# AdaLN transformer layer with differential and sparse attention and gated FFN

A Trainium2 kernel in Tile, and a series of changes to it. Each change is traced through the code, then its result is given.

The kernel computes one layer for 256 tokens, held as two tiles of 128, with projection weights streamed by SP into `raw` and split by ScalarE and VectorE into F32R halves `whi` and `wlo`. `mm3` multiplies activation halves with weight halves in three TensorE products that accumulate in PSUM banks. The input projection runs over five groups of k blocks, attention jobs interleave with its last group, and `w_o`, gate, up and down projections follow. Modulation vectors come from `ada` units that are loaded up to `AHEAD` units early and stepped between weight blocks. The framework orders reads and writes of each tile, and tiles that share a tag hand slots on in the order of their first writes; `keep_in_program_order` pins chosen instructions.

## The inputs

The reference program's inputs, by name, type and shape:

~~~text
x: float32 [1, 256, 2048]
c: float32 [1, 2048]
positions: int32 [1, 256]
w_ada: float32 [1, 2048, 12288]
b_ada: float32 [1, 12288]
g_attn_pre: float32 [1, 2048]
g_attn_post: float32 [1, 2048]
g_ffn_pre: float32 [1, 2048]
g_ffn_post: float32 [1, 2048]
w_in: float32 [1, 2048, 5456]
lambda_q1: float32 [1, 64]
lambda_k1: float32 [1, 64]
lambda_q2: float32 [1, 64]
lambda_k2: float32 [1, 64]
g_diff_sub: float32 [1, 128]
w_o: float32 [1, 2048, 2048]
w_gate: float32 [1, 2048, 5632]
w_up: float32 [1, 2048, 5632]
w_down: float32 [1, 5632, 2048]
~~~

## The kernel

This version passes the check below.

~~~python
import math
from contextlib import ExitStack
import numpy as np
import concourse.bacc as _bacc
import concourse.bass as bass
import concourse.tile as tile
from concourse import mybir
from concourse.bass_utils import run_bass_kernel_spmd as _run
from concourse.masks import make_identity
from concourse._compat import with_exitstack
F32 = mybir.dt.float32
F32R = mybir.dt.float32r
I32 = mybir.dt.int32
BF16 = mybir.dt.bfloat16
AF = mybir.ActivationFunctionType
ALU = mybir.AluOpType
AX = mybir.AxisListType
PSUM = bass.MemoryType.PSUM
P = 128
S = 256
T = 2
D = 2048
KT = D // P
NPROJ = 5456
DFF = 5632
EPS = 1e-6
NEG = -(2.0 ** 100)
TOPK = min(256, S // 4)
C_DQ, C_DK, C_DV, C_SQ, C_SK, C_SV, C_IQ, C_IK, C_IW = (
    0, 1024, 2048, 3072, 4096, 4224, 4352, 5376, 5440)
LAM_INIT = 0.8 - 0.6 * math.exp(-0.3 * 0)
IDX_SCALE = (16 ** -0.5) * (64 ** -0.5)
INV_FREQ = [float(np.float32(500000.0 ** (-(2 * i) / 32.0))) for i in range(16)]
TWO_PI = 2.0 * math.pi
GROUPS = (1, 1, 2, 4, 8)
GA_DVE = (2, 3)
F_DVE = (2,)
A_DVE = ()
X_AT = (512, 1024, 2048)
PIN = True
RATE = (1, 1, 1, 2)
ATT = 1
FRATE = 2
RAW = 6
WB = 3
AHEAD = 3
GF_EVERY = 2
NSPLIT = 2
NCOLS = 113
CW1 = 6.28125
CW2 = 0.0019350051879882812
CW3 = TWO_PI - CW1 - CW2
class Packed:
    def __init__(self, flat):
        self.flat, self.at, self.loads = flat, 0, []
    def take(self, k0, nk, c0, n):
        a, self.at = self.at, self.at + P * nk * n
        self.loads.append((a, k0, nk, c0, n))
        return self.flat[a:self.at].rearrange("(p k n) -> p k n", k=nk, n=n)
    def lay_out(self, w):
        o = np.empty(w.size, w.dtype)
        assert self.at == w.size
        for a, k0, nk, c0, n in self.loads:
            v = w[k0 * P:(k0 + nk) * P, c0:c0 + n].reshape(nk, P, n)
            o[a:a + P * nk * n] = v.transpose(1, 0, 2).reshape(-1)
        return o
@with_exitstack
def layer(ctx, tc, x, vecs, positions, w_ada, b_ada, g_attn_post, g_ffn_post, w_in, lambda_q1,
          lambda_k1, lambda_q2, lambda_k2, w_o, w_gate, w_up, w_down, out):
    nc = tc.nc
    PE, DVE, ACT, POOL, SP = nc.tensor, nc.vector, nc.scalar, nc.gpsimd, nc.sync
    uid = [0]
    def nm(s):
        uid[0] += 1
        return f"{s}{uid[0]}"
    const = ctx.enter_context(tc.tile_pool(name="const", bufs=1))
    wp = ctx.enter_context(tc.tile_pool(name="wp", bufs=1))
    big = ctx.enter_context(tc.tile_pool(name="big", bufs=1))
    mmp = ctx.enter_context(tc.tile_pool(name="mmp", bufs=4, space=PSUM))
    trp = ctx.enter_context(tc.tile_pool(name="trp", bufs=3, space=PSUM))
    adp = ctx.enter_context(tc.tile_pool(name="adp", bufs=1, space=PSUM))
    def mm_bank():
        return mmp.tile([P, 512], F32, tag="mm", name=nm("mm"))
    def tr_bank():
        return trp.tile([P, 512], F32, tag="tr", name=nm("tr"))
    def ct(shape, name, dt=F32):
        return const.tile(shape, dt, tag=name, name=name)
    ident = ct([P, P], "ident")
    make_identity(nc, ident)
    ones = ct([P, P], "ones")
    POOL.memset(ones, 1.0)
    nhalf = ct([P, 8], "nhalf")
    POOL.memset(nhalf, -0.5)
    M = ct([P, 384], "mask")
    POOL.memset(M, 0.0)
    for c0 in (0, 256):
        POOL.affine_select(out=M[:, c0:c0 + P], in_=M[:, c0:c0 + P], pattern=[[-1, P]],
                           compare_op=ALU.is_ge, fill=NEG, base=0, channel_multiplier=1)
    warm = ct([P, 1], "warm")
    ACT.activation(warm, nhalf[:, 0:1], AF.Silu)
    sel = ct([P, 2], "sel")
    for i in range(2):
        DVE.tensor_reduce(sel[:, i:i + 1], ident[:, i::32], axis=AX.X, op=ALU.add)
    cols = ct([P, NCOLS], "cols")
    SP.dma_start(cols, vecs)
    pos_i = ct([P, T], "pos_i", I32)
    ACT.dma_start(pos_i, positions[0].rearrange("(t p) -> p t", p=P))
    class Halves:
        def __init__(self, name, nk):
            self.parts = [big.tile([P, nk, S], F32R, tag=f"big{i}", name=nm(name)) for i in range(2)]
        def __getitem__(self, at):
            return self.parts[at[1]][(at[0],) + at[2:]]
    xs = big.tile([P, T, D], F32, tag="big0", name="xs")
    xT = big.tile([P, KT, S], F32, tag="big1", name="xT")
    xd = x[0].rearrange("(t p) d -> p t d", p=P)
    for t in range(T):
        SP.dma_start(xs[:, t], xd[:, t])
    gA, bA, gF, bF = cols[:, 16:32], cols[:, 32:64], cols[:, 64:80], cols[:, 80:112]
    csil = ct([P, KT], "csil")
    ACT.activation(csil, cols[:, 0:16], AF.Silu)
    c33 = ct([P, KT, 33], "c33")
    POOL.memset(c33, 0.0)
    DVE.tensor_copy(c33[:, :, 1], csil)
    def rstd(o, ss, n, width, eng=DVE):
        t_ = const.tile([P, n], F32, tag=f"rs{n}", name=nm("rs"), bufs=2)
        eng.tensor_scalar(t_, ss, 1.0 / width, EPS, op0=ALU.mult, op1=ALU.add)
        POOL.tensor_tensor(o, t_, nhalf[:, :n], op=ALU.pow)
    def wload(rows, k0, nk, c0, n, more=None, pin=False):
        raw = wp.tile([P, 2048], F32, tag="raw", name=nm("raw"), bufs=RAW)
        rv = raw[:, :nk * n].rearrange("p (k n) -> p k n", n=n)
        SP.dma_start(rv, rows.take(k0, nk, c0, n))
        parts = {}
        for a in range(0, nk, 2):
            m = min(2, nk - a)
            step = min(n, 1024 // m)
            for b in range(0, n, step):
                w = min(step, n - b)
                if more is not None and a + m == nk:
                    hi = more.tile([P, 1024], F32R, tag="xhi", name=nm("xhi"))
                    lo = more.tile([P, 1024], F32R, tag="xlo", name=nm("xlo"))
                else:
                    hi = wp.tile([P, 1024], F32R, tag="whi", name=nm("whi"), bufs=WB)
                    lo = wp.tile([P, 1024], F32R, tag="wlo", name=nm("wlo"), bufs=WB)
                hv = hi[:, :m * w].rearrange("p (k n) -> p k n", n=w)
                lv = lo[:, :m * w].rearrange("p (k n) -> p k n", n=w)
                src = rv[:, a:a + m, b:b + w]
                made = [ACT.activation(hv, src, AF.Copy),
                        DVE.tensor_tensor(lv, src, hv.bitcast(F32), op=ALU.subtract)]
                if pin:
                    for i in made:
                        tc.keep_in_program_order(i)
                for i in range(m):
                    for q in range(0, w, 512):
                        e = min(q + 512, w)
                        parts[k0 + a + i, (b + q) // 512] = (hv[:, i, q:e], lv[:, i, q:e])
        return parts
    def mm3(ps, L, lk, t, whi, wlo, start, stop, pin=False):
        hi, lo = L[:, 0, lk, t * P:(t + 1) * P], L[:, 1, lk, t * P:(t + 1) * P]
        i = PE.matmul(ps, lhsT=hi, rhs=whi, start=start, stop=False)
        if pin:
            tc.keep_in_program_order(i)
        PE.matmul(ps, lhsT=hi, rhs=wlo, start=False, stop=False)
        PE.matmul(ps, lhsT=lo, rhs=whi, start=False, stop=stop)
    modA = ct([P, 2, KT], "modA")
    modF = ct([P, 2, KT], "modF")
    units, loaded, used, after = [], [0], [0], []
    def ada_block(col0s, n, on_pe, finish, brow=None):
        st = {}
        kk = 2048 // n
        nu = KT // kk
        nb = len(col0s)
        def new_acc(b):
            st["acc", b] = wp.tile([P, 512], F32, tag="aacc", name=nm("aacc"), bufs=2)
        def load(b, u):
            if u == 0 and brow is not None and (b == 0 or not on_pe):
                new_acc(b)
                if not on_pe:
                    POOL.memset(st["acc", b], 0.0)
                SP.dma_start(st["acc", b][0:1], brow)
            raw = wp.tile([P, 2048], F32, tag="raw", name=nm("raw"), bufs=RAW)
            st[b, u] = raw.rearrange("p (k n) -> p k n", n=n)
            SP.dma_start(st[b, u], w_ada.take(u * kk, kk, col0s[b], n))
        def use(b, u):
            if u == 0 and b == 0 and on_pe:
                st["ps"] = adp.tile([P, 512], F32, tag="ad", name=nm("ad"))
            if u == 0 and brow is None and not on_pe:
                new_acc(b)
            for i in range(kk):
                k = u * kk + i
                w = st[b, u][:, i, :]
                if on_pe:
                    j = k % 4
                    extra = brow is not None and j == 0
                    PE.matmul(st["ps"][32 * j:32 * j + 32, :n], lhsT=c33[:, k, 1 - b:33 - b], rhs=w,
                              start=(b == 0 and k < 4), stop=(b == nb - 1 and k >= 12 and not extra),
                              tile_position=(0, 32 * j))
                    continue
                acc = st["acc", b][:, :n]
                if k == 0 and brow is None:
                    DVE.tensor_scalar(acc, w, csil[:, 0:1], None, op0=ALU.mult)
                else:
                    DVE.scalar_tensor_tensor(acc, w, csil[:, k:k + 1], acc, op0=ALU.mult, op1=ALU.add)
            if u == nu - 1 and b == nb - 1:
                if on_pe:
                    if brow is None:
                        new_acc(0)
                    acc = st["acc", 0]
                    if brow is not None:
                        PE.matmul(st["ps"][0:32, :n], lhsT=ident[0:1, 0:32], rhs=acc[0:1, :n],
                                  start=False, stop=True, tile_position=(0, 0))
                    ACT.activation(acc[:, :n], st["ps"][:, :n], AF.Copy)
                    after.append(lambda: finish([acc]))
                else:
                    after.append(lambda: finish([st["acc", b] for b in range(nb)]))
        for b in range(nb):
            for u in range(nu):
                units.append((lambda b=b, u=u: load(b, u), lambda b=b, u=u: use(b, u)))
    def ada_loads():
        while loaded[0] < min(len(units), used[0] + AHEAD):
            units[loaded[0]][0]()
            loaded[0] += 1
    def ada_finish():
        while after:
            after.pop(0)()
    def ada_step(n=1):
        for _ in range(n):
            ada_finish()
            ada_loads()
            if used[0] < len(units):
                units[used[0]][1]()
                used[0] += 1
        ada_loads()
    def ada_until(n):
        if used[0] < n:
            ada_step(n - used[0])
        ada_finish()
    def ada_cols(dst, chunk, bcol, g, col, n, on_pe):
        m, k0 = n // P, col // P
        def finish(accs):
            ps = tr_bank()
            for i in range(m):
                if len(accs) == 1:
                    PE.matmul(ps[:, 2 * i:2 * i + 2], lhsT=accs[0][:, i * P:(i + 1) * P], rhs=sel,
                              start=True, stop=True)
                else:
                    for b in range(2):
                        PE.matmul(ps[:, 2 * i + b:2 * i + b + 1], lhsT=accs[b][:, i * P:(i + 1) * P],
                                  rhs=ones[:, 0:1], start=True, stop=True)
            d = dst[:, :, k0:k0 + m]
            DVE.tensor_tensor(d, ps[:, :2 * m].rearrange("p (m b) -> p b m", b=2),
                              bcol.rearrange("p (b k) -> p b k", b=2)[:, :, k0:k0 + m], op=ALU.add)
            DVE.scalar_tensor_tensor(d[:, 1], d[:, 1], 1.0, g[:, k0:k0 + m], op0=ALU.add, op1=ALU.mult)
        ada_block([chunk * D + col, (chunk + 1) * D + col], n, on_pe, finish)
    def ada_gate(G, chunk, col, on_pe):
        c0 = chunk * D + col
        def finish(accs):
            ps = tr_bank()
            PE.matmul(ps, lhsT=ones, rhs=accs[0], start=True, stop=True)
            DVE.tensor_tensor(G[:, col:col + 512], ps, G[:, col:col + 512], op=ALU.mult)
        ada_block([c0], 512, on_pe, finish, b_ada[0:1, c0:c0 + 512])
    ssx = ct([P, T], "ssx")
    rx = ct([P, T], "rx")
    for t in range(T):
        ACT.activation(xT[:, 8 * t:8 * t + 8], xs[:, t].rearrange("p (k q) -> p k q", q=S), AF.Square, accum_out=ssx[:, t:t + 1])
    rstd(rx, ssx, T, D)
    msx = ct([P, T], "msx")
    DVE.tensor_scalar(msx, ssx, 1.0 / D, EPS, op0=ALU.mult, op1=ALU.add)
    st3 = ct([P, T, 3, 5], "st3")
    POOL.memset(st3, 0.0)
    POOL.memset(st3[:, :, 0, 4:5], EPS)
    def x_tiles(k0):
        for t in range(T):
            xc = xs[:, t, k0 * P:(k0 + 4) * P]
            DVE.tensor_scalar(xc, xc, rx[:, t:t + 1], None, op0=ALU.mult)
            tr = tr_bank()
            for i in range(4):
                PE.transpose(tr[:, i * P:(i + 1) * P], xs[:, t, (k0 + i) * P:(k0 + i + 1) * P], ident)
            ACT.activation(xT[:, k0:k0 + 4, t * P:(t + 1) * P],
                           tr.rearrange("p (k q) -> p k q", k=4), AF.Copy)
    x_tiles(0)
    def make_h(H, src, mod, k, qs=slice(0, S), lk=None, on_act=True):
        lk = k if lk is None else lk
        n = qs.stop - qs.start
        hf = wp.tile([P, S], F32, tag="hf", name=nm("hf"), bufs=2)
        hi, lo = H[:, 0, lk, qs], H[:, 1, lk, qs]
        if on_act:
            ACT.activation(hf[:, :n], src, AF.Identity, bias=mod[:, 0, k:k + 1], scale=mod[:, 1, k:k + 1])
            ACT.activation(hi, hf[:, :n], AF.Copy)
        else:
            ACT.activation(hi, src, AF.Identity, bias=mod[:, 0, k:k + 1], scale=mod[:, 1, k:k + 1])
            DVE.tensor_scalar(hf[:, :n], src, mod[:, 1, k:k + 1], mod[:, 0, k:k + 1],
                              op0=ALU.mult, op1=ALU.add)
        DVE.tensor_tensor(lo, hf[:, :n], hi.bitcast(F32), op=ALU.subtract)
    ph1 = ExitStack()
    pp = ph1.enter_context(tc.tile_pool(name="pp", bufs=1))
    PR = pp.tile([P, T, NPROJ], F32, tag="PR", name="PR")
    Hs = {}
    def group_h(gi, k0, nk):
        if gi % 2:
            H = big.tile([P, 2, max(GROUPS[1::2]), S], F32R, tag="big0", name=nm("h"))
        else:
            H = pp.tile([P, 2, max(GROUPS[0::2]), S], F32R, tag="h0", name=nm("h"))
        for k in range(nk):
            make_h(H, xT[:, k0 + k, :], modA, k0 + k, lk=k)
        Hs[gi] = H
    lam_t = ct([P, 2], "lam_t")
    nlam = ct([P, 1], "nlam")
    def rope(t, c0, heads, d):
        rot = d // 4
        f = rot // 2
        n = heads * rot
        xv = PR[:, t, c0:c0 + heads * d].rearrange("p (h d) -> p h d", d=d)[:, :, :rot] \
            .rearrange("p h (s f) -> p h s f", s=2)
        cst, snt = (cs8, sn8) if f == 8 else (cs, sn)
        m1 = pp.tile([P, P], F32, tag="rp1", name=nm("rp1"), bufs=1)
        m2 = pp.tile([P, P], F32, tag="rp2", name=nm("rp2"), bufs=1)
        v1 = m1[:, :n].rearrange("p (h s f) -> p h s f", s=2, f=f)
        v2 = m2[:, :n].rearrange("p (h s f) -> p h s f", s=2, f=f)
        DVE.tensor_tensor(v1, xv, cst[:, t, None, None, :].to_broadcast([P, heads, 2, f]), op=ALU.mult)
        for s in range(2):
            DVE.tensor_tensor(v2[:, :, s, :], xv[:, :, 1 - s, :],
                               snt[:, t, s, None, :].to_broadcast([P, heads, f]), op=ALU.mult)
        DVE.tensor_tensor(xv, v1, v2, op=ALU.add)
    score = pp.tile([P, 384], F32, tag="score", name="score")
    nsel = pp.tile([P, 384], F32, tag="nsel", name="nsel")
    iwS = pp.tile([P, T, 16], F32, tag="iwS", name="iwS")
    ikT = pp.tile([P, S], F32, tag="ikT", name="ikT")
    skT = pp.tile([P, S], F32, tag="skT", name="skT")
    SEG = (slice(0, 128), slice(128, 384))
    acc_started = [False]
    def idx_keys():
        ik2 = pp.tile([P, T, 2, 64], F32, tag="on", name="ik2", bufs=2)
        tr = tr_bank()
        for t in range(T):
            src = PR[:, t, C_IK:C_IK + 64]
            DVE.tensor_copy(ik2[:, t], src[:, None, :].to_broadcast([P, 2, 64]))
            DVE.tensor_scalar(iwS[:, t], PR[:, t, C_IW:C_IW + 16], IDX_SCALE, None, op0=ALU.mult)
            PE.transpose(tr[:, t * P:(t + 1) * P], ik2[:, t].rearrange("p a b -> p (a b)"), ident)
        DVE.tensor_copy(ikT, tr[:, :S])
    def to_T(dst_cols):
        tr = tr_bank()
        for i, (t, c0) in enumerate(dst_cols):
            PE.transpose(tr[:, i * P:(i + 1) * P], PR[:, t, c0:c0 + P], ident)
        n = len(dst_cols) * P
        o = pp.tile([P, 512], F32, tag="qT", name=nm("qT"), bufs=2)
        ACT.activation(o[:, :n], tr[:, :n], AF.Copy)
        return o
    def idx_pairs(p0):
        st = {}
        def s0():
            st["q"] = to_T([(0, C_IQ + p0 * P), (1, C_IQ + p0 * P),
                            (0, C_IQ + (p0 + 1) * P), (1, C_IQ + (p0 + 1) * P)])
        def pair(j):
            sc = [tr_bank() for _ in range(2)]
            for t in range(T):
                for i in range(2):
                    r = slice(64 * i, 64 * i + 64)
                    PE.matmul(sc[i][:, SEG[t]], lhsT=st["q"][r, (2 * j + t) * P:(2 * j + t + 1) * P],
                              rhs=ikT[r, :P * (t + 1)], start=True, stop=True)
            for i in range(2):
                rl = pp.tile([P, 384], F32, tag="pT", name=nm("rl"), bufs=2)
                ACT.activation(rl, sc[i][:, :384], AF.Relu)
                h = 2 * (p0 + j) + i
                for t in range(T):
                    w = iwS[:, t, h:h + 1]
                    if not acc_started[0]:
                        DVE.tensor_scalar(score[:, SEG[t]], rl[:, SEG[t]], w, None, op0=ALU.mult)
                    else:
                        DVE.scalar_tensor_tensor(score[:, SEG[t]], rl[:, SEG[t]], w,
                                                 score[:, SEG[t]], op0=ALU.mult, op1=ALU.add)
                acc_started[0] = True
        return [s0, lambda: pair(0), lambda: pair(1)]
    jobs, newjobs, active = [], [], []
    def attn_step(admit=1):
        for _ in range(admit):
            if jobs:
                active.append(jobs.pop(0))
        for j in list(active):
            j.pop(0)()
            if not j:
                active.remove(j)
    def top_k():
        m8 = pp.tile([P, T, 8], F32, tag="m8", name="m8")
        def head():
            tr = tr_bank()
            for t in range(T):
                PE.transpose(tr[:, t * P:(t + 1) * P], PR[:, t, C_SK:C_SK + P], ident)
            DVE.tensor_copy(skT, tr[:, :S])
            DVE.tensor_tensor(score, score, M, op=ALU.add)
        def rounds(r0):
            for r in range(r0, r0 + 2):
                for t in range(T):
                    src = (score if r == 0 else nsel)[:, SEG[t]]
                    DVE.max(m8[:, t], src)
                    DVE.match_replace(nsel[:, SEG[t]], m8[:, t], src, NEG)
        def tail():
            DVE.tensor_tensor(nsel, nsel, score, op=ALU.is_equal)
            DVE.tensor_scalar(nsel, nsel, NEG, None, op0=ALU.mult)
        return [head] + [lambda r=r: rounds(r) for r in range(0, TOPK // 8, 2)] + [tail]
    mixT = [None]
    mixed = set()
    def scores(mms):
        sc = [tr_bank() for _ in range(2)]
        for t in range(T):
            for i in range(2):
                l, r = mms(i, t)
                PE.matmul(sc[i][:, SEG[t]], lhsT=l, rhs=r, start=True, stop=True)
        return sc
    def softmax_parts(sc, mask, scale):
        s = pp.tile([P, 2, 384], F32, tag="sc", name=nm("s"), bufs=2)
        mn = pp.tile([P, 2, T], F32, tag="mx", name=nm("mx"), bufs=2)
        l = pp.tile([P, 2, T], F32, tag="l", name=nm("l"), bufs=2)
        for i in range(2):
            for t in range(T):
                DVE.tensor_tensor_reduce(out=s[:, i, SEG[t]], in0=sc[i][:, SEG[t]], in1=mask[:, SEG[t]],
                                         scale=-scale, scalar=2.0 ** 120, op0=ALU.add, op1=ALU.min,
                                         accum_out=mn[:, i, t:t + 1])
            for t in range(T):
                ACT.activation(s[:, i, SEG[t]], s[:, i, SEG[t]], AF.Exp, scale=-1.0,
                               bias=mn[:, i, t:t + 1], accum_out=l[:, i, t:t + 1])
        return s, l
    def p_T(s2d):
        tr = tr_bank()
        for i in range(3):
            PE.transpose(tr[:, i * P:(i + 1) * P], s2d[:, i * P:(i + 1) * P], ident)
        o = pp.tile([P, 384], F32, tag="pT", name=nm("pT"), bufs=2)
        ACT.activation(o, tr[:, :384], AF.Copy)
        return o
    def dsa_pair(j):
        mt = mixT[0]
        c0 = C_SQ + 2 * j * P
        st = {}
        def s0():
            st["q"] = to_T([(0, c0), (1, c0), (0, c0 + P), (1, c0 + P)])
        def s1():
            qT = st["q"]
            sc = scores(lambda i, t: (qT[:, (2 * i + t) * P:(2 * i + t + 1) * P], skT[:, :P * (t + 1)]))
            st["s"], st["l"] = softmax_parts(sc, nsel, 128 ** -0.5)
        def s2():
            s, l = st["s"], st["l"]
            DVE.reciprocal(l, l)
            for i in range(2):
                for t in range(T):
                    ACT.activation(s[:, i, SEG[t]], s[:, i, SEG[t]], AF.Copy, scale=l[:, i, t:t + 1])
            st["p"] = [p_T(s[:, i]) for i in range(2)]
        def s3():
            o = tr_bank()
            v0, v1 = PR[:, 0, C_SV:C_SV + P], PR[:, 1, C_SV:C_SV + P]
            for i in range(2):
                pT, b = st["p"][i], 256 * i
                PE.matmul(o[:, b:b + P], lhsT=v0, rhs=pT[:, 0:128], start=True, stop=True)
                PE.matmul(o[:, b + P:b + 256], lhsT=v0, rhs=pT[:, 128:256], start=True, stop=False)
                PE.matmul(o[:, b + P:b + 256], lhsT=v1, rhs=pT[:, 256:384], start=False, stop=True)
            k = 8 + 2 * j
            ov = o.rearrange("p (k q) -> p k q", k=2)
            ACT.activation(mt[:, 0, k:k + 2, :], ov, AF.Copy)
            DVE.tensor_tensor(mt[:, 1, k:k + 2, :], ov, mt[:, 0, k:k + 2, :].bitcast(F32),
                              op=ALU.subtract)
            mixed.update((k, k + 1))
        return [s0, s1, s2, s3]
    def diff_head(h):
        mt = mixT[0]
        cq, ck, cv = C_DQ + h * P, C_DK + h * P, C_DV + h * P
        st = {}
        def s0():
            st["qk"] = to_T([(0, cq), (1, cq), (0, ck), (1, ck)])
        def s1():
            qk = st["qk"]
            sc = scores(lambda i, t: (qk[64 * i:64 * i + 64, t * P:(t + 1) * P],
                                      qk[64 * i:64 * i + 64, 256:256 + P * (t + 1)]))
            st["s"], st["l"] = softmax_parts(sc, M, 64 ** -0.5)
        def s2():
            s, l = st["s"], st["l"]
            rl = st["rl"] = pp.tile([P, 2, T], F32, tag="rcp", name=nm("rcp"), bufs=4)
            DVE.reciprocal(rl, l)
            w = pp.tile([P, T], F32, tag="w", name=nm("w"), bufs=2)
            DVE.scalar_tensor_tensor(w, l[:, 0, :], nlam, rl[:, 1, :], op0=ALU.mult, op1=ALU.mult)
            for t in range(T):
                DVE.scalar_tensor_tensor(s[:, 0, SEG[t]], s[:, 1, SEG[t]], w[:, t:t + 1],
                                         s[:, 0, SEG[t]], op0=ALU.mult, op1=ALU.add)
            st["a"] = p_T(s[:, 0])
        def s3():
            aT, rl = st["a"], st["rl"]
            v0, v1 = PR[:, 0, cv:cv + P], PR[:, 1, cv:cv + P]
            o = tr_bank()
            PE.matmul(o[:, 0:P], lhsT=aT[:, 0:128], rhs=v0, start=True, stop=True)
            PE.matmul(o[:, P:256], lhsT=aT[:, 128:256], rhs=v0, start=True, stop=False)
            PE.matmul(o[:, P:256], lhsT=aT[:, 256:384], rhs=v1, start=False, stop=True)
            on = st["on"] = pp.tile([P, T, P], F32, tag="on", name=nm("on"), bufs=2)
            ss = pp.tile([P, T], F32, tag="ss", name=nm("ss"), bufs=2)
            for t in range(T):
                ACT.activation(on[:, t], o[:, t * P:(t + 1) * P], AF.Square, scale=rl[:, 0, t:t + 1],
                               accum_out=ss[:, t:t + 1])
            rs = pp.tile([P, T], F32, tag="rsd", name=nm("rsd"), bufs=2)
            rstd(rs, ss, T, P)
            POOL.tensor_tensor(rs, rs, rl[:, 0, :], op=ALU.mult)
            for t in range(T):
                ACT.activation(on[:, t], o[:, t * P:(t + 1) * P], AF.Copy, scale=rs[:, t:t + 1])
        def s4():
            tr = tr_bank()
            for t in range(T):
                PE.transpose(tr[:, t * P:(t + 1) * P], st["on"][:, t], ident)
            ACT.activation(mt[:, 0, h, :], tr[:, :S], AF.Copy, scale=g08)
            DVE.scalar_tensor_tensor(mt[:, 1, h, :], tr[:, :S], g08, mt[:, 0, h, :].bitcast(F32),
                                     op0=ALU.mult, op1=ALU.subtract)
            mixed.add(h)
        return [s0, s1, s2, s3, s4]
    Ga = big.tile([P, D], F32, tag="Ga", name="Ga")
    def attend(ci):
        c0 = ci * 512
        for t in range(T):
            if ci == 10:
                rope(t, C_IQ + 12 * 64, 5, 64)
            elif ci == 9:
                rope(t, C_IQ + 4 * 64, 8, 64)
            elif ci == 8:
                rope(t, C_IQ, 4, 64)
                rope(t, C_SK, 1, 128)
            elif ci in (6, 7):
                rope(t, c0, 4, 128)
            elif ci < 4:
                rope(t, c0, 8, 64)
        if ci == 10:
            idx_keys()
            newjobs.append(idx_pairs(6))
        elif ci == 9:
            newjobs.extend([idx_pairs(2), idx_pairs(4)])
        elif ci == 8:
            newjobs.extend([idx_pairs(0), top_k()])
        elif ci in (6, 7):
            newjobs.extend([dsa_pair(2 * (ci - 6) + j) for j in range(2)])
        elif ci in (2, 3):
            newjobs.extend([diff_head(4 * (ci - 2) + j) for j in range(4)])
    g08 = ct([P, 1], "g08")
    DVE.tensor_scalar(g08, cols[:, 112:113], 1.0 - LAM_INIT, None, op0=ALU.mult)
    invf = ct([P, 16], "invf")
    for i in range(16):
        POOL.memset(invf[:, i:i + 1], INV_FREQ[i])
    posf = ct([P, T], "posf")
    DVE.tensor_copy(posf, pos_i)
    ang = ct([P, T, 16], "ang")
    for t in range(T):
        DVE.tensor_scalar(ang[:, t], invf, posf[:, t:t + 1], None, op0=ALU.mult)
    turn_i = ct([P, T, 16], "turn_i", I32)
    turn = ct([P, T, 16], "turn")
    DVE.tensor_scalar(turn, ang, 1.0 / TWO_PI, None, op0=ALU.mult)
    DVE.tensor_copy(turn_i, turn)
    DVE.tensor_copy(turn, turn_i)
    for cw in (CW1, CW2, CW3):
        DVE.scalar_tensor_tensor(ang, turn, -cw, ang, op0=ALU.mult, op1=ALU.add)
    for sgn in (1.0, -1.0):
        DVE.tensor_scalar(turn, ang, sgn * math.pi, sgn * -TWO_PI,
                          op0=ALU.is_gt if sgn > 0 else ALU.is_lt, op1=ALU.mult)
        DVE.tensor_tensor(ang, ang, turn, op=ALU.add)
    DVE.tensor_scalar(ang, ang, 3.1415925, -3.1415925, op0=ALU.min, op1=ALU.max)
    sn = ct([P, T, 2, 16], "sn")
    cs = ct([P, T, 16], "cs")
    ACT.activation(sn[:, :, 1, :], ang, AF.Sin)
    ACT.activation(cs, ang, AF.Sin, scale=0.5)
    DVE.tensor_scalar(sn[:, :, 0, :], sn[:, :, 1, :], -1.0, None, op0=ALU.mult)
    DVE.tensor_tensor(cs, cs, cs, op=ALU.mult)
    DVE.tensor_scalar(cs, cs, -2.0, 1.0, op0=ALU.mult, op1=ALU.add)
    sn8 = ct([P, T, 2, 8], "sn8")
    cs8 = ct([P, T, 8], "cs8")
    DVE.tensor_copy(sn8.rearrange("p t s f -> p (t s) f"),
                    sn.rearrange("p t s f -> p (t s) f")[:, :, ::2])
    DVE.tensor_copy(cs8, cs[:, :, ::2])
    sizes = GROUPS
    need, k0 = [], 0
    for gi, nk in enumerate(sizes):
        k = k0
        while k < k0 + nk:
            w = next(w for w in (4, 2, 1) if w <= k0 + nk - k)
            ada_cols(modA, 0, bA, gA, k * P, w * P, k not in A_DVE)
            k += w
        need.append(len(units))
        k0 += nk
    order = (0, 2, 4, 10, 9, 8, 1, 3, 5, 6, 7)
    while used[0] < need[0]:
        units[used[0]][0]()
        units[used[0]][1]()
        used[0] += 1
    loaded[0] = used[0]
    ada_finish()
    group_h(0, 0, sizes[0])
    for b in range(4):
        ada_gate(Ga, 2, b * 512, b not in GA_DVE)
    need_ga = len(units)
    for b in range(4):
        ada_cols(modF, 3, bF, gF, b * 512, 512, b not in F_DVE)
        if b == 1:
            need_f1 = len(units)
    need_f2 = len(units)
    k0 = 0
    for gi, nk in enumerate(sizes):
        first, last = gi == 0, gi == len(sizes) - 1
        if last:
            mixT[0] = Halves("mixT", KT)
            tc.keep_in_program_order(SP.dma_start(Ga, g_attn_post[0].partition_broadcast(P)))
        if gi == 2:
            lamv = wp.tile([P, 4, 64], F32, tag="hf", name="lamv", bufs=2)
            for i, lv in enumerate((lambda_q1, lambda_k1, lambda_q2, lambda_k2)):
                tc.keep_in_program_order(SP.dma_start(lamv[:, i, :], lv[0].partition_broadcast(P)))
        if gi == 3:
            for i in range(2):
                DVE.tensor_tensor(lamv[:, 2 * i], lamv[:, 2 * i], lamv[:, 2 * i + 1], op=ALU.mult)
                DVE.tensor_reduce(lam_t[:, i:i + 1], lamv[:, 2 * i], axis=AX.X, op=ALU.add)
            ACT.activation(lam_t, lam_t, AF.Exp)
            DVE.scalar_tensor_tensor(nlam, lam_t[:, 1:2], -LAM_INIT, lam_t[:, 0:1],
                                     op0=ALU.add, op1=ALU.subtract)
        W = {1: 2048, 2: 1024}.get(nk, 512)
        spans = [(c, min(W, NPROJ - c)) for c in range(0, NPROJ, W)]
        if last:
            spans = [(512 * ci, min(512, NPROJ - 512 * ci)) for ci in order]
        blocks = [(si, a) for si in range(len(spans)) for a in range(k0, k0 + nk, 4)]
        ns = len(blocks)
        banks = {}
        for bi, (si, a) in enumerate(blocks):
            s0, sw = spans[si]
            tl = wload(w_in, a, min(4, k0 + nk - a), s0, sw, pin=first and bi == 0 and PIN)
            for b in range(0, sw, 512):
                c0, n = s0 + b, min(512, sw - b)
                if a == k0:
                    banks[c0] = [mm_bank() for _ in range(T)]
                for k in range(a, min(a + 4, k0 + nk)):
                    whi, wlo = tl[k, b // 512]
                    for t in range(T):
                        mm3(banks[c0][t][:, :n], Hs[gi], k - k0, t, whi, wlo, k == k0, k == k0 + nk - 1)
                if a + 4 < k0 + nk:
                    continue
                if first and c0 in X_AT:
                    x_tiles(4 + 4 * X_AT.index(c0))
                for t in range(T):
                    dst = PR[:, t, c0:c0 + n]
                    if first:
                        ACT.activation(dst, banks[c0][t][:, :n], AF.Copy)
                    else:
                        DVE.tensor_tensor(dst, banks[c0][t][:, :n], dst, op=ALU.add)
                if last:
                    attend(c0 // 512)
            if last:
                ada_step(RATE[bi % len(RATE)])
                for _ in range(ATT):
                    attn_step()
                jobs.extend(newjobs)
                newjobs.clear()
            else:
                lo_, hi_ = need[gi], need[gi + 1]
                goal = lo_ + -(-(hi_ - lo_) * (bi + 1) // max(1, ns - 2))
                if used[0] < min(goal, hi_):
                    ada_step(min(goal, hi_) - used[0])
                elif bi == ns - 2:
                    ada_until(hi_)
                    group_h(gi + 1, k0 + nk, sizes[gi + 1])
        k0 += nk
    mt = mixT[0]
    ry = ct([P, T], "ry")
    def post(bank, t, ci, G, ss, dst, prev=None, stay=False):
        cs_ = slice(ci * 512, ci * 512 + 512)
        src = bank
        if prev is not None:
            DVE.tensor_tensor(dst[:, t, cs_], bank, dst[:, t, cs_], op=ALU.add)
            src = dst[:, t, cs_]
        j = tr_bank()
        ACT.activation(j, src, AF.Square, accum_out=ss[:, t, ci:ci + 1])
        DVE.tensor_tensor(bank if stay else dst[:, t, cs_], src, G[:, cs_], op=ALU.mult)
    def post_attn(bank, t, ci):
        cs_ = slice(ci * 512, ci * 512 + 512)
        j = tr_bank()
        ACT.activation(j, bank, AF.Square, scale=D ** -0.5, accum_out=st3[:, t, 0, ci:ci + 1])
        DVE.tensor_tensor(y[:, t, cs_], bank, Ga[:, cs_], op=ALU.mult)
        j2 = ph2.tile([P, 512], F32, tag="sil", name=nm("j2"), bufs=3)
        DVE.tensor_tensor_reduce(out=j2, in0=y[:, t, cs_], in1=x1[:, t, cs_], scale=2.0 / D, scalar=0.0,
                                 op0=ALU.mult, op1=ALU.add, accum_out=st3[:, t, 1, ci:ci + 1])
        ACT.activation(j, y[:, t, cs_], AF.Square, scale=D ** -0.5, accum_out=st3[:, t, 2, ci:ci + 1])
    def tail_pair(rows, L, kbase, nk, cs, banks, side, done):
        blocks = [(a, ci) for a in range(0, nk - 4, 4) for ci in cs]
        for a, ci in blocks:
            for (k, _), (whi, wlo) in wload(rows, kbase + a, 4, ci * 512, 512).items():
                for t in range(T):
                    mm3(banks[ci, t], *L(k - kbase), t, whi, wlo, k == kbase, False)
            side()
        tl = {ci: wload(rows, kbase + nk - 4, 4, ci * 512, 512, ph2 if ci == cs[1] else None)
              for ci in cs}
        for t in range(T):
            for ci in cs:
                for (k, _), (whi, wlo) in tl[ci].items():
                    mm3(banks[ci, t], *L(k - kbase), t, whi, wlo, k == kbase, k == kbase + nk - 1,
                        pin=True)
            done[0](t)
        for t in range(T):
            done[1](t)
    def side():
        ada_step(1)
        for _ in range(ATT):
            attn_step()
    def need_mix(ks):
        while not mixed.issuperset(ks):
            attn_step()
    banks = {(ci, t): mm_bank() for ci in (0, 1) for t in range(T)}
    for a in (0, 4, 8, 12):
        need_mix(range(a, a + 4))
        for ci in (0, 1):
            for (k, _), (whi, wlo) in wload(w_o, a, 4, ci * 512, 512).items():
                for t in range(T):
                    mm3(banks[ci, t], mt, k, t, whi, wlo, k == 0, k == KT - 1)
            side()
    while jobs or active:
        attn_step()
    ph1.close()
    ph2 = ctx.enter_context(tc.tile_pool(name="ph2", bufs=1))
    x1 = ph2.tile([P, T, D], F32, tag="x1", name="x1")
    for t in range(T):
        tc.keep_in_program_order(SP.dma_start(x1[:, t], xd[:, t]))
    y = ph2.tile([P, T, D], F32, tag="y", name="y")
    ada_until(need_ga)
    for ci in (0, 1):
        for t in range(T):
            post_attn(banks[ci, t], t, ci)
    H2 = ph2.tile([P, 2, KT, S], F32R, tag="h2", name="h2")
    sst = ct([P, T], "sst")
    mean = ct([P, T, 3], "mean")
    r1 = ct([P, T], "r1")
    dg = [ph2.tile([P, P], F32, tag=f"dg{t}", name=f"dg{t}") for t in range(T)]
    def h2_tiles(t, k0, k1):
        qs = slice(t * P, (t + 1) * P)
        for k in range(k0, k1, 4):
            tr = tr_bank()
            for i in range(4):
                PE.matmul(tr[:, i * P:(i + 1) * P], lhsT=x1[:, t, (k + i) * P:(k + i + 1) * P],
                          rhs=dg[t], start=True, stop=True)
            for i in range(0, 4, 2):
                hf = wp.tile([P, S], F32, tag="hf", name=nm("hf"), bufs=2)
                for j in range(2):
                    src, kk = tr[:, (i + j) * P:(i + j + 1) * P], k + i + j
                    sc, sh = modF[:, 1, kk:kk + 1], modF[:, 0, kk:kk + 1]
                    if j:
                        ACT.activation(hf[:, P:], src, AF.Identity, bias=sh, scale=sc)
                    else:
                        DVE.tensor_scalar(hf[:, :P], src, sc, sh, op0=ALU.mult, op1=ALU.add)
                hi, lo = (H2[:, h, k + i:k + i + 2, qs] for h in range(2))
                hv = hf.rearrange("p (k q) -> p k q", k=2)
                ACT.activation(hi, hv, AF.Copy)
                DVE.tensor_tensor(lo, hv, hi.bitcast(F32), op=ALU.subtract)
    def residual(t):
        for ci in (2, 3):
            post_attn(banks[ci, t], t, ci)
        DVE.tensor_reduce(mean[:, t], st3[:, t], axis=AX.X, op=ALU.add)
        rt = ry[:, t:t + 1]
        POOL.tensor_tensor(rt, mean[:, t, 0:1], nhalf[:, 0:1], op=ALU.pow)
        m = mean[:, t, 1:2]
        DVE.scalar_tensor_tensor(m, mean[:, t, 2:3], rt, m, op0=ALU.mult, op1=ALU.add)
        tc.keep_in_program_order(
            DVE.scalar_tensor_tensor(m, m, rt, msx[:, t:t + 1], op0=ALU.mult, op1=ALU.add))
        POOL.tensor_tensor(r1[:, t:t + 1], m, nhalf[:, 0:1], op=ALU.pow)
        POOL.tensor_scalar(dg[t], ident, r1[:, t:t + 1], None, op0=ALU.mult)
        for h in range(2):
            hs = slice(1024 * h, 1024 * h + 1024)
            tc.keep_in_program_order(
                DVE.scalar_tensor_tensor(x1[:, t, hs], y[:, t, hs], rt, x1[:, t, hs], op0=ALU.mult, op1=ALU.add))
    def first_half(t):
        if t == 0:
            ada_until(need_f1)
        h2_tiles(t, 0, 8)
    banks = {(ci, t): mm_bank() for ci in (2, 3) for t in range(T)}
    tail_pair(w_o, lambda k: (mt, k), 0, KT, (2, 3), banks, side, (residual, first_half))
    Gf = big.tile([P, D], F32, tag="Ga", name="Gf")
    tc.keep_in_program_order(SP.dma_start(Gf, g_ffn_post[0].partition_broadcast(P)))
    ssf = ct([P, T, 4], "ssf")
    NG = (4, 4, 3)
    fc = 0
    for gi, ng in enumerate(NG):
        gT = Halves("gT", 16)
        def gslot(k):
            return gT, k
        parts = {}
        if gi == 0:
            part = [ph2.tile([P, 8, 512], F32, tag="y", name="part"),
                    ph2.tile([P, 8, 512], F32, tag="part", name="part2") if NSPLIT > 2 else None]
            for lc in range(NSPLIT):
                for wi, w in enumerate((w_gate, w_up)):
                    banks = [mm_bank() for _ in range(T)]
                    for a in range(0, 8, 4):
                        tl = wload(w, a, 4, lc * 512, 512)
                        for t in range(T):
                            for (k, _), (whi, wlo) in tl.items():
                                mm3(banks[t], H2, k, t, whi, wlo, k == 0, k == 7)
                        if used[0] < need_f2:
                            ada_step(min(FRATE, need_f2 - used[0]))
                    for t in range(T):
                        pt = parts[lc, wi, t] = part[lc // 2][:, 4 * (lc % 2) + 2 * wi + t, :]
                        ACT.activation(pt, banks[t], AF.Copy)
            ada_until(need_f2)
            for t in range(T):
                h2_tiles(t, 8, 16)
            for b in range(4):
                ada_gate(Gf, 5, b * 512, False)
        for lc in range(ng):
            c0 = fc * 512
            sil = []
            for wi, w in enumerate((w_gate, w_up)):
                banks = [mm_bank() for _ in range(T)]
                first = 8 if (lc, wi, 0) in parts else 0
                for a in range(first, KT, 4):
                    for (k, _), (whi, wlo) in wload(w, a, 4, c0, 512).items():
                        for t in range(T):
                            mm3(banks[t], H2, k, t, whi, wlo, k == first, k == KT - 1)
                    if (lc > 0 or gi) and (a // 4) % GF_EVERY == 0:
                        ada_step()
                for t in range(T):
                    src = banks[t]
                    if first:
                        src = parts[lc, wi, t]
                        DVE.tensor_tensor(src, banks[t], src, op=ALU.add)
                    if wi == 0:
                        s_ = ph2.tile([P, 512], F32, tag="sil", name=nm("sil"), bufs=3)
                        ACT.activation(s_, src, AF.Silu)
                        sil.append(s_)
                    else:
                        DVE.tensor_tensor(sil[t], src, sil[t], op=ALU.mult)
                        tr = tr_bank()
                        for i in range(4):
                            PE.transpose(tr[:, i * P:(i + 1) * P], sil[t][:, i * P:(i + 1) * P], ident)
                        g, k = gslot(4 * lc)
                        qs = slice(t * P, (t + 1) * P)
                        tv = tr.rearrange("p (k q) -> p k q", k=4)
                        ACT.activation(g[:, 0, k:k + 4, qs], tv, AF.Copy)
                        DVE.tensor_tensor(g[:, 1, k:k + 4, qs], tv,
                                          g[:, 0, k:k + 4, qs].bitcast(F32), op=ALU.subtract)
            fc += 1
        if gi == 0:
            ff = ph2.tile([P, T, D], F32, tag="y", name="ff")
        def partial(bank, t, ci):
            dst = ff[:, t, ci * 512:ci * 512 + 512]
            if gi == 0:
                ACT.activation(dst, bank, AF.Copy)
            else:
                DVE.tensor_tensor(dst, bank, dst, op=ALU.add)
        kbase = (fc - ng) * 4
        nk = ng * 4
        last = gi == len(NG) - 1
        for ci in range(2 if last else 4):
            banks = [mm_bank() for _ in range(T)]
            for a in range(0, nk, 4):
                for (k, _), (whi, wlo) in wload(w_down, kbase + a, 4, ci * 512, 512).items():
                    g, gk = gslot(k - kbase)
                    for t in range(T):
                        mm3(banks[t], g, gk, t, whi, wlo, k == kbase, k == kbase + nk - 1)
            for t in range(T):
                if not last:
                    partial(banks[t], t, ci)
                else:
                    post(banks[t], t, ci, Gf, ssf, ff, prev=True)
    od = out[0].rearrange("(t p) d -> p t d", p=P)
    def out_block(t, ci):
        cs_ = slice(ci * 512, ci * 512 + 512)
        DVE.scalar_tensor_tensor(ff[:, t, cs_], banks[ci, t] if ci > 1 else ff[:, t, cs_], ry[:, t:t + 1],
                                 x1[:, t, cs_], op0=ALU.mult, op1=ALU.add)
        SP.dma_start(od[:, t, cs_], ff[:, t, cs_])
    def finish_out(t):
        for ci in (2, 3):
            post(banks[ci, t], t, ci, Gf, ssf, ff, prev=True, stay=True)
            if t:
                out_block(0, ci)
        DVE.tensor_reduce(sst[:, t:t + 1], ssf[:, t], axis=AX.X, op=ALU.add)
        rstd(ry[:, t:t + 1], sst[:, t:t + 1], 1, D)
        for ci in range(4 if t else 2):
            out_block(t, ci)
    banks = {(ci, t): mm_bank() for ci in (2, 3) for t in range(T)}
    tail_pair(w_down, gslot, kbase, nk, (2, 3), banks, lambda: None, (finish_out, lambda t: None))
NAMES = ("x", "vecs", "positions", "w_ada", "b_ada", "g_attn_post", "g_ffn_post", "w_in",
         "lambda_q1", "lambda_k1", "lambda_q2", "lambda_k2", "w_o", "w_gate", "w_up", "w_down")
PACKED = ("w_ada", "w_in", "w_o", "w_gate", "w_up", "w_down")
def kernel(**inputs):
    b = inputs["b_ada"][0]
    rows = [inputs["c"][0], inputs["g_attn_pre"][0], b[:4096], inputs["g_ffn_pre"][0], b[6144:10240],
            inputs["g_diff_sub"][0]]
    inputs["vecs"] = np.concatenate([np.asarray(r) for r in rows]).reshape(NCOLS, P).T
    arrays = {n: np.ascontiguousarray(inputs[n]) for n in NAMES}
    nc = _bacc.Bacc("TRN2", target_bir_lowering=False, num_devices=1)
    args = {}
    for n, a in arrays.items():
        shape = (a.size,) if n in PACKED else a.shape
        ap = nc.dram_tensor(f"in_{n}_dram", shape, mybir.dt.from_np(a.dtype), kind="ExternalInput").ap()
        args[n] = Packed(ap) if n in PACKED else ap
    o = nc.dram_tensor("out_0_dram", (1, S, D), F32, kind="ExternalOutput").ap()
    with tile.TileContext(nc, schedule_with_timeline_sim=True) as tc:
        layer(tc, *args.values(), o)
    for n in PACKED:
        arrays[n] = args[n].lay_out(arrays[n][0])
    r = _run(nc, [{f"in_{n}_dram": a for n, a in arrays.items()}], core_ids=[0])
    return r.results[0]["out_0_dram"]
~~~

## The check

Each version is built for the chip and then run in the instruction-level simulator with its race detector on. The run must end, and the outputs must be finite and agree with the reference within bounds. A version can fail by a data race (a PSUM bank conflict among them), a semaphore race, a deadlock, NaN or inf, wrong values, a read of memory that it has not written, or a refusal by the build. The simulator fills memory that was never written with NaN and refuses most reads of bytes that still belong to an earlier tile. Tile gives a tile its slot at its first write; tiles of one tag take their slots in the order in which the code first writes them, while other ready work may be reordered; a deadlock over slots is found when the kernel is built.

## Change 1, to the kernel above

~~~diff
--- before.py
+++ after.py
@@ -135,9 +135,9 @@
             step = min(n, 1024 // m)
             for b in range(0, n, step):
                 w = min(step, n - b)
-                if more is not None and a + m == nk:
-                    hi = more.tile([P, 1024], F32R, tag="xhi", name=nm("xhi"))
-                    lo = more.tile([P, 1024], F32R, tag="xlo", name=nm("xlo"))
+                home = more[a // 2] if more else None
+                if home is not None:
+                    hi, lo = home
                 else:
                     hi = wp.tile([P, 1024], F32R, tag="whi", name=nm("whi"), bufs=WB)
                     lo = wp.tile([P, 1024], F32R, tag="wlo", name=nm("wlo"), bufs=WB)
@@ -674,17 +674,19 @@
                                  op0=ALU.mult, op1=ALU.add, accum_out=st3[:, t, 1, ci:ci + 1])
         ACT.activation(j, y[:, t, cs_], AF.Square, scale=D ** -0.5, accum_out=st3[:, t, 2, ci:ci + 1])
     def tail_pair(rows, L, kbase, nk, cs, banks, side, done):
-        blocks = [(a, ci) for a in range(0, nk - 4, 4) for ci in cs]
-        for a, ci in blocks:
+        blocks = [(a, ci) for a in range(0, nk, 4) for ci in cs]
+        for a, ci in blocks[:-3]:
             for (k, _), (whi, wlo) in wload(rows, kbase + a, 4, ci * 512, 512).items():
                 for t in range(T):
                     mm3(banks[ci, t], *L(k - kbase), t, whi, wlo, k == kbase, False)
             side()
-        tl = {ci: wload(rows, kbase + nk - 4, 4, ci * 512, 512, ph2 if ci == cs[1] else None)
-              for ci in cs}
+        spare = [tuple(ph2.tile([P, 1024], F32R, tag=tag, name=nm(tag)) for tag in ("xhi", "xlo"))]
+        spare += [tuple(H2[:, i, k:k + 4, :].rearrange("p k q -> p (k q)") for i in range(2)) for k in (8, 12)]
+        homes = (None, (None, spare[0]), spare[1:])
+        tl = [(ci, wload(rows, kbase + a, 4, ci * 512, 512, homes[i])) for i, (a, ci) in enumerate(blocks[-3:])]
         for t in range(T):
-            for ci in cs:
-                for (k, _), (whi, wlo) in tl[ci].items():
+            for ci, ws in tl:
+                for (k, _), (whi, wlo) in ws.items():
                     mm3(banks[ci, t], *L(k - kbase), t, whi, wlo, k == kbase, k == kbase + nk - 1,
                         pin=True)
             done[0](t)
~~~

The change makes `tail_pair` hold back the last three weight blocks instead of two, placing the extra split halves in `xhi`, `xlo` and columns 8 to 15 of `H2`. Two things are to be checked: whether those columns of `H2` hold no live activations while they carry weights, and whether the halves left in `whi` and `wlo` fit `WB` slots until the second `t` pass has read them.

`spare[1:]` views `H2[:, i, k:k + 4, :]` for k 8 and 12, 4 × 256 = 1024 elements per half. In the `w_o` call `first_half` runs `h2_tiles(t, 0, 8)`, which writes columns 0 to 7 only, and the FFN split loop reads `range(0, 8, 4)`. Activations enter columns 8 to 15 in `h2_tiles(t, 8, 16)`, a write to the same tile coded after the weight matmuls and ordered behind them. In the `w_down` call every `mm3(banks[t], H2, ...)` comes earlier, and `finish_out` reads no `H2`. The columns are free both times.

A block splits into two pairs, at `a` 0 and 2. Of the three held blocks, the first takes 2 `whi` and 2 `wlo`, the second takes 1 of each plus `spare[0]`, and the third takes both `H2` pairs. That is 3 per tag against `WB = 3`. `residual` and `finish_out` call no `wload`, so nothing asks for a fourth before the second `t` pass has read them. The loop takes the other 5 of 8 blocks, or 3 of 6, so each k enters once.

Verdict: it passes the check.

Result: the version passed the check.

## Change 2, to the kernel above

~~~diff
--- before.py
+++ after.py
@@ -263,11 +263,6 @@
     for t in range(T):
         ACT.activation(xT[:, 8 * t:8 * t + 8], xs[:, t].rearrange("p (k q) -> p k q", q=S), AF.Square, accum_out=ssx[:, t:t + 1])
     rstd(rx, ssx, T, D)
-    msx = ct([P, T], "msx")
-    DVE.tensor_scalar(msx, ssx, 1.0 / D, EPS, op0=ALU.mult, op1=ALU.add)
-    st3 = ct([P, T, 3, 5], "st3")
-    POOL.memset(st3, 0.0)
-    POOL.memset(st3[:, :, 0, 4:5], EPS)
     def x_tiles(k0):
         for t in range(T):
             xc = xs[:, t, k0 * P:(k0 + 4) * P]
@@ -617,7 +612,10 @@
         banks = {}
         for bi, (si, a) in enumerate(blocks):
             s0, sw = spans[si]
-            tl = wload(w_in, a, min(4, k0 + nk - a), s0, sw, pin=first and bi == 0 and PIN)
+            tl = wload(w_in, a, min(4, k0 + nk - a), s0, sw)
+            if first and bi == 0:
+                for xk in range(4, KT, 4):
+                    x_tiles(xk)
             for b in range(0, sw, 512):
                 c0, n = s0 + b, min(512, sw - b)
                 if a == k0:
@@ -654,6 +652,7 @@
                     group_h(gi + 1, k0 + nk, sizes[gi + 1])
         k0 += nk
     mt = mixT[0]
+    ssy = ct([P, T, 4], "ssy")
     ry = ct([P, T], "ry")
     def post(bank, t, ci, G, ss, dst, prev=None, stay=False):
         cs_ = slice(ci * 512, ci * 512 + 512)
@@ -664,15 +663,6 @@
         j = tr_bank()
         ACT.activation(j, src, AF.Square, accum_out=ss[:, t, ci:ci + 1])
         DVE.tensor_tensor(bank if stay else dst[:, t, cs_], src, G[:, cs_], op=ALU.mult)
-    def post_attn(bank, t, ci):
-        cs_ = slice(ci * 512, ci * 512 + 512)
-        j = tr_bank()
-        ACT.activation(j, bank, AF.Square, scale=D ** -0.5, accum_out=st3[:, t, 0, ci:ci + 1])
-        DVE.tensor_tensor(y[:, t, cs_], bank, Ga[:, cs_], op=ALU.mult)
-        j2 = ph2.tile([P, 512], F32, tag="sil", name=nm("j2"), bufs=3)
-        DVE.tensor_tensor_reduce(out=j2, in0=y[:, t, cs_], in1=x1[:, t, cs_], scale=2.0 / D, scalar=0.0,
-                                 op0=ALU.mult, op1=ALU.add, accum_out=st3[:, t, 1, ci:ci + 1])
-        ACT.activation(j, y[:, t, cs_], AF.Square, scale=D ** -0.5, accum_out=st3[:, t, 2, ci:ci + 1])
     def tail_pair(rows, L, kbase, nk, cs, banks, side, done):
         blocks = [(a, ci) for a in range(0, nk - 4, 4) for ci in cs]
         for a, ci in blocks:
@@ -716,48 +706,35 @@
     ada_until(need_ga)
     for ci in (0, 1):
         for t in range(T):
-            post_attn(banks[ci, t], t, ci)
+            post(banks[ci, t], t, ci, Ga, ssy, y)
     H2 = ph2.tile([P, 2, KT, S], F32R, tag="h2", name="h2")
     sst = ct([P, T], "sst")
-    mean = ct([P, T, 3], "mean")
+    ss1 = ct([P, T, 2], "ss1")
+    sss = ct([P, T], "sss")
     r1 = ct([P, T], "r1")
     dg = [ph2.tile([P, P], F32, tag=f"dg{t}", name=f"dg{t}") for t in range(T)]
     def h2_tiles(t, k0, k1):
-        qs = slice(t * P, (t + 1) * P)
         for k in range(k0, k1, 4):
             tr = tr_bank()
             for i in range(4):
                 PE.matmul(tr[:, i * P:(i + 1) * P], lhsT=x1[:, t, (k + i) * P:(k + i + 1) * P],
                           rhs=dg[t], start=True, stop=True)
-            for i in range(0, 4, 2):
-                hf = wp.tile([P, S], F32, tag="hf", name=nm("hf"), bufs=2)
-                for j in range(2):
-                    src, kk = tr[:, (i + j) * P:(i + j + 1) * P], k + i + j
-                    sc, sh = modF[:, 1, kk:kk + 1], modF[:, 0, kk:kk + 1]
-                    if j:
-                        ACT.activation(hf[:, P:], src, AF.Identity, bias=sh, scale=sc)
-                    else:
-                        DVE.tensor_scalar(hf[:, :P], src, sc, sh, op0=ALU.mult, op1=ALU.add)
-                hi, lo = (H2[:, h, k + i:k + i + 2, qs] for h in range(2))
-                hv = hf.rearrange("p (k q) -> p k q", k=2)
-                ACT.activation(hi, hv, AF.Copy)
-                DVE.tensor_tensor(lo, hv, hi.bitcast(F32), op=ALU.subtract)
+            for i in range(4):
+                make_h(H2, tr[:, i * P:(i + 1) * P], modF, k + i, slice(t * P, (t + 1) * P),
+                       on_act=i % 2 == 1)
     def residual(t):
         for ci in (2, 3):
-            post_attn(banks[ci, t], t, ci)
-        DVE.tensor_reduce(mean[:, t], st3[:, t], axis=AX.X, op=ALU.add)
-        rt = ry[:, t:t + 1]
-        POOL.tensor_tensor(rt, mean[:, t, 0:1], nhalf[:, 0:1], op=ALU.pow)
-        m = mean[:, t, 1:2]
-        DVE.scalar_tensor_tensor(m, mean[:, t, 2:3], rt, m, op0=ALU.mult, op1=ALU.add)
-        tc.keep_in_program_order(
-            DVE.scalar_tensor_tensor(m, m, rt, msx[:, t:t + 1], op0=ALU.mult, op1=ALU.add))
-        POOL.tensor_tensor(r1[:, t:t + 1], m, nhalf[:, 0:1], op=ALU.pow)
-        POOL.tensor_scalar(dg[t], ident, r1[:, t:t + 1], None, op0=ALU.mult)
+            post(banks[ci, t], t, ci, Ga, ssy, y)
+        DVE.tensor_reduce(sst[:, t:t + 1], ssy[:, t], axis=AX.X, op=ALU.add)
+        rstd(ry[:, t:t + 1], sst[:, t:t + 1], 1, D)
         for h in range(2):
             hs = slice(1024 * h, 1024 * h + 1024)
-            tc.keep_in_program_order(
-                DVE.scalar_tensor_tensor(x1[:, t, hs], y[:, t, hs], rt, x1[:, t, hs], op0=ALU.mult, op1=ALU.add))
+            DVE.scalar_tensor_tensor(x1[:, t, hs], y[:, t, hs], ry[:, t:t + 1], x1[:, t, hs],
+                                     op0=ALU.mult, op1=ALU.add)
+            ACT.activation(y[:, t, hs], x1[:, t, hs], AF.Square, accum_out=ss1[:, t, h:h + 1])
+        POOL.tensor_tensor(sss[:, t:t + 1], ss1[:, t, 0:1], ss1[:, t, 1:2], op=ALU.add)
+        rstd(r1[:, t:t + 1], sss[:, t:t + 1], 1, D, POOL)
+        POOL.tensor_scalar(dg[t], ident, r1[:, t:t + 1], None, op0=ALU.mult)
     def first_half(t):
         if t == 0:
             ada_until(need_f1)
~~~

The change computes the second norm from squares of the updated `x1`, fills `H2` through `make_h`, and calls `x_tiles` for chunks 4, 8 and 12 after the first, now unpinned, `wload`. Two things are to be checked: whether `ss1` covers both halves of the updated `x1` before `r1` is formed, and whether each chunk of `xs` is scaled by `rx` exactly once.

In `residual`, each `h` of `range(2)` rewrites `x1[:, t, hs]` and then squares that half into `ss1[:, t, h:h + 1]`. `sss` adds the two entries, and `rstd(r1[:, t:t + 1], sss[:, t:t + 1], 1, D, POOL)` reads the sum. The halves cover 2 × 1024 = `D` columns, so `r1` is formed from the whole updated row.

`x_tiles` multiplies its slice of `xs` by `rx` in place, then transposes it into `xT`. The added loop calls it for 4, 8 and 12 at `bi == 0`. The lines `if first and c0 in X_AT:` and `x_tiles(4 + 4 * X_AT.index(c0))` remain, and within the same group they call 4, 8 and 12 again at `c0` 512, 1024 and 2048. The second call scales data already scaled, so `xT` blocks 4 to 15 end as x·rx².

`GROUPS` puts those blocks in the last two groups, which build their halves after both calls. Twelve of sixteen k blocks carry a surplus `rx`, which is 1 only for a token whose mean square plus `EPS` is 1, while blocks 0 to 3 do not. The projections, and the output, come out wrong.

Verdict: it gives wrong values.

Result: the version gave wrong values.

~~~text
output 0 (1, 256, 2048): relative error 2.749e-02 (under 2e-2 is asked for); farthest at (0, 103, 608): 6.190220355987549 for 5.632882118225098
~~~

## Change 3, on top of change 1

~~~diff
--- before.py
+++ after.py
@@ -674,8 +674,8 @@
                                  op0=ALU.mult, op1=ALU.add, accum_out=st3[:, t, 1, ci:ci + 1])
         ACT.activation(j, y[:, t, cs_], AF.Square, scale=D ** -0.5, accum_out=st3[:, t, 2, ci:ci + 1])
     def tail_pair(rows, L, kbase, nk, cs, banks, side, done):
-        blocks = [(a, ci) for a in range(0, nk, 4) for ci in cs]
-        for a, ci in blocks[:-3]:
+        blocks = [(a, ci) for a in range(0, nk - 4, 4) for ci in cs]
+        for a, ci in blocks:
             for (k, _), (whi, wlo) in wload(rows, kbase + a, 4, ci * 512, 512).items():
                 for t in range(T):
                     mm3(banks[ci, t], *L(k - kbase), t, whi, wlo, k == kbase, False)
~~~

The change builds `blocks` in `tail_pair` from `range(0, nk - 4, 4)` and runs the first loop over all of it, with `tl` taken from `blocks[-3:]`. Two things are to be checked: whether the weights held for both `t` passes fit the `whi` and `wlo` slots and `homes`, and whether the loop and `tl` together load and accumulate every block of the `nk` range exactly once.

`homes` is as in the version it starts from. The first block of `tl` takes 2 `whi` and 2 `wlo`, the second 1 of each plus `spare[0]`, and the third the two `H2` pairs. That is 3 per tag against `WB = 3`, and the loop's own halves are read within their own trip. The slots suffice.

For `w_o`, `nk` is 16, so `range(0, nk - 4, 4)` gives 0, 4, 8 and `blocks` has 6 entries. The loop now loads all 6, and `blocks[-3:]`, which is (4, 3), (8, 2), (8, 3), loads three of them again. Each `wload` calls `rows.take`, which advances `self.at` by 128 × 4 × 512 elements. The 2048 × 2048 matrix holds 16 such pieces. Columns 0 and 1 took 8 earlier, the loop takes 6 and `tl` asks for 3, 17 in all. The third `tl` load starts exactly at the end of `flat`, and its slice in `take` is out of range.

A second fault is that k blocks 12 to 15 are never multiplied into the banks of `ci` 2 and 3, and three blocks are added twice. The slice fails while the kernel is being traced, before any matmul runs.

Verdict: the build refuses it.

Result: the version was refused by the build.

~~~text
IndexError: slice (Some(4194304), Some(4456448), None) for dimension 0 is out of range [0, 4194304] for [4194304]
  line 768, in layer: tail_pair(w_o, lambda k: (mt, k), 0, KT, (2, 3), banks, side, (residual, first_half))
  line 686, in tail_pair: tl = [(ci, wload(rows, kbase + a, 4, ci * 512, 512, homes[i])) for i, (a, ci) in enumerate(blocks[-3:])]
  line 131, in wload: SP.dma_start(rv, rows.take(k0, nk, c0, n))
  line 59, in take: return self.flat[a:self.at].rearrange("(p k n) -> p k n", k=nk, n=n)
~~~
